# A change to a kernel

A Trainium2 kernel in Tile. Each change is traced through the code before it is run; then its result is given, and at the end why.

## The reference

~~~python
import math
import jax, jax.numpy as jnp
from jax import lax
import numpy as np
D_MODEL = 2048
BATCH = 1
SEQ = 256
DEPTH = 1
DEC_BATCH = 8
DEC_SEQ = 8
PAST_LEN = 2048
PAGE_SIZE = 128
RET_WIDTH = D_MODEL // 2
SGU_WIDTH = D_MODEL - RET_WIDTH
RET_HEADS = 8
RET_DK = RET_WIDTH // RET_HEADS
RET_DV = RET_WIDTH // RET_HEADS
SGU_GROUPS = 8
SGU_CH = SGU_WIDTH // SGU_GROUPS
CHUNK = 128
D_FF = 4 * D_MODEL
IN_WIDTH = 4 * RET_WIDTH + 2 * SGU_WIDTH
ROPE_THETA = 10000.0
EPS = 1e-6
kernel_name = "hybrid_retention_sgu_decoder_step"
def rmsnorm(x, g):
    xf = x.astype(jnp.float32)
    y = xf * lax.rsqrt(jnp.mean(xf * xf, axis=-1, keepdims=True) + EPS) * g.astype(jnp.float32)
    return y.astype(x.dtype)
def layernorm(x, g, b):
    xf = x.astype(jnp.float32)
    mu = jnp.mean(xf, axis=-1, keepdims=True)
    var = jnp.mean(jnp.square(xf - mu), axis=-1, keepdims=True)
    y = (xf - mu) * lax.rsqrt(var + EPS)
    if g is not None:
        y = y * g.astype(jnp.float32) + b.astype(jnp.float32)
    return y.astype(x.dtype)
def rotary(x, pos):
    d = x.shape[-1]
    inv = 1.0 / (ROPE_THETA ** (jnp.arange(0, d, 2, dtype=jnp.float32) / d))
    ang = pos.astype(jnp.float32)[:, None] * inv[None, :]
    cos = jnp.cos(ang)[None, :, None, :]
    sin = jnp.sin(ang)[None, :, None, :]
    xf = x.astype(jnp.float32)
    x1, x2 = xf[..., : d // 2], xf[..., d // 2:]
    return jnp.concatenate([x1 * cos - x2 * sin, x1 * sin + x2 * cos], axis=-1)
def retention(q, k, v, s0, clen):
    B, L, H, _ = q.shape
    n = L // clen
    def chunks(t):
        return t.astype(jnp.float32).reshape(B, n, clen, H, t.shape[-1]).transpose(1, 0, 3, 2, 4)
    qc, kc, vc = chunks(q), chunks(k), chunks(v)
    lg = jnp.log(1.0 - jnp.power(2.0, -5.0 - jnp.arange(H, dtype=jnp.float32)))
    idx = jnp.arange(clen, dtype=jnp.float32)
    diff = idx[:, None] - idx[None, :]
    dmask = jnp.where(diff[None] >= 0, jnp.exp(jnp.maximum(diff, 0.0)[None] * lg[:, None, None]), 0.0)
    cross = jnp.exp((idx + 1.0)[None, :] * lg[:, None])
    sdec = jnp.exp((clen - 1.0 - idx)[None, :] * lg[:, None])
    cdec = jnp.exp(clen * lg)
    def step(S, inp):
        qb, kb, vb = inp
        scores = jnp.einsum('bhnd,bhmd->bhnm', qb, kb) * dmask[None]
        o = jnp.einsum('bhnm,bhme->bhne', scores, vb) \
            + jnp.einsum('bhnd,bhde->bhne', qb, S) * cross[None, :, :, None]
        S_new = S * cdec[None, :, None, None] \
            + jnp.einsum('bhmd,bhme->bhde', kb * sdec[None, :, :, None], vb)
        return S_new, o
    S, o = lax.scan(step, s0.astype(jnp.float32), (qc, kc, vc))
    o = o.transpose(1, 0, 3, 2, 4).reshape(B, L, H, vc.shape[-1])
    return o, S
def spatial_gate(vn, w_s, b_s, clen):
    B, L, _ = vn.shape
    n = L // clen
    vr = vn.reshape(B, n, clen, SGU_GROUPS, SGU_CH)
    tri = jnp.tril(jnp.ones((clen, clen), dtype=w_s.dtype))
    w = w_s[:, :clen, :clen] * tri[None]
    s = jnp.einsum('gts,bnsgc->bntgc', w, vr) + b_s[:, :clen].T[None, None, :, :, None]
    return s.reshape(B, L, SGU_WIDTH)
def hybrid_layer(x, c, pos, s0, w_ada, b_ada, g_pre_mix, g_post_mix, g_pre_ffn, g_post_ffn,
                 w_in, w_s, b_s, ln_g, ln_b, w_o, w_ff1, w_ff2):
    B, L, _ = x.shape
    dt = x.dtype
    mod = (jax.nn.silu(c.astype(jnp.float32)) @ w_ada.astype(jnp.float32) + b_ada.astype(jnp.float32)).astype(dt)
    sh1, sc1, gt1, sh2, sc2, gt2 = jnp.split(mod[:, None, :], 6, axis=-1)
    h = rmsnorm(x, g_pre_mix) * (1 + sc1) + sh1
    z = h @ w_in
    q, k, v, g, u, vs = jnp.split(z, np.cumsum([RET_WIDTH] * 4 + [SGU_WIDTH])[:].tolist(), axis=-1)
    q = rotary(q.reshape(B, L, RET_HEADS, RET_DK), pos)
    k = rotary(k.reshape(B, L, RET_HEADS, RET_DK), pos) * (RET_DK ** -0.5)
    v = v.reshape(B, L, RET_HEADS, RET_DV)
    clen = min(CHUNK, L)
    o, S = retention(q, k, v, s0, clen)
    o = layernorm(o, None, None).astype(dt).reshape(B, L, RET_WIDTH)
    ret_out = jax.nn.silu(g) * o
    u = jax.nn.gelu(u)
    vn = layernorm(jax.nn.gelu(vs), ln_g, ln_b)
    sgu_out = u * spatial_gate(vn, w_s, b_s, clen)
    m = jnp.concatenate([ret_out, sgu_out], axis=-1) @ w_o
    x = x + gt1 * rmsnorm(m, g_post_mix)
    h2 = rmsnorm(x, g_pre_ffn) * (1 + sc2) + sh2
    f = jnp.square(jax.nn.relu(h2 @ w_ff1)) @ w_ff2
    x = x + gt2 * rmsnorm(f, g_post_ffn)
    return x, S, vn
def setup_inputs(seed: int = 0) -> dict:
    key = jax.random.key(seed)
    ks = jax.random.split(key, 24)
    f32 = jnp.float32
    nrm = lambda k, shape, s: jax.random.normal(k, shape, f32) * s
    return {
        "x_prompt": nrm(ks[0], (BATCH, SEQ, D_MODEL), 1.0),
        "x_sample": nrm(ks[1], (DEC_BATCH, DEC_SEQ, D_MODEL), 1.0),
        "state_ret": nrm(ks[2], (DEPTH, DEC_BATCH, RET_HEADS, RET_DK, RET_DV), 0.1),
        "c_prompt": nrm(ks[3], (BATCH, D_MODEL), 1.0),
        "c_sample": nrm(ks[4], (DEC_BATCH, D_MODEL), 1.0),
        "w_ada": nrm(ks[5], (DEPTH, D_MODEL, 6 * D_MODEL), D_MODEL ** -0.5),
        "b_ada": nrm(ks[6], (DEPTH, 6 * D_MODEL), 0.02),
        "g_pre_mix": 1.0 + nrm(ks[7], (DEPTH, D_MODEL), 0.02),
        "g_post_mix": 1.0 + nrm(ks[8], (DEPTH, D_MODEL), 0.02),
        "g_pre_ffn": 1.0 + nrm(ks[9], (DEPTH, D_MODEL), 0.02),
        "g_post_ffn": 1.0 + nrm(ks[10], (DEPTH, D_MODEL), 0.02),
        "w_in": nrm(ks[11], (DEPTH, D_MODEL, IN_WIDTH), D_MODEL ** -0.5),
        "w_s": nrm(ks[12], (DEPTH, SGU_GROUPS, CHUNK, CHUNK), 0.5 * CHUNK ** -0.5),
        "b_s": 1.0 + nrm(ks[13], (DEPTH, SGU_GROUPS, CHUNK), 0.02),
        "ln_g": 1.0 + nrm(ks[14], (DEPTH, SGU_WIDTH), 0.02),
        "ln_b": nrm(ks[15], (DEPTH, SGU_WIDTH), 0.02),
        "w_o": nrm(ks[16], (DEPTH, RET_WIDTH + SGU_WIDTH, D_MODEL), (RET_WIDTH + SGU_WIDTH) ** -0.5),
        "w_ff1": nrm(ks[17], (DEPTH, D_MODEL, D_FF), D_MODEL ** -0.5),
        "w_ff2": nrm(ks[18], (DEPTH, D_FF, D_MODEL), D_FF ** -0.5),
    }
def reference(x_prompt, x_sample, state_ret, c_prompt, c_sample, w_ada, b_ada, g_pre_mix,
              g_post_mix, g_pre_ffn, g_post_ffn, w_in, w_s, b_s, ln_g, ln_b, w_o, w_ff1, w_ff2):
    pos_prompt = jnp.arange(SEQ, dtype=jnp.int32)
    pos_sample = PAST_LEN + jnp.arange(DEC_SEQ, dtype=jnp.int32)
    yp, ys = x_prompt, x_sample
    sp_list, ss_list, vs_list = [], [], []
    for l in range(DEPTH):
        w = (w_ada[l], b_ada[l], g_pre_mix[l], g_post_mix[l], g_pre_ffn[l], g_post_ffn[l],
             w_in[l], w_s[l], b_s[l], ln_g[l], ln_b[l], w_o[l], w_ff1[l], w_ff2[l])
        s0_prompt = jnp.zeros((BATCH, RET_HEADS, RET_DK, RET_DV), jnp.float32)
        yp, sp, _ = hybrid_layer(yp, c_prompt, pos_prompt, s0_prompt, *w)
        ys, ss, vn_s = hybrid_layer(ys, c_sample, pos_sample, state_ret[l], *w)
        sp_list.append(sp)
        ss_list.append(ss)
        vs_list.append(vn_s)
    state_ret_prompt = jnp.stack(sp_list)
    state_ret_sample = jnp.stack(ss_list)
    sgu_v_sample = jnp.stack(vs_list)
    return (yp, ys, state_ret_prompt, state_ret_sample, sgu_v_sample)
_drawn_inputs = setup_inputs
def setup_inputs(seed=0):
    import zlib
    import numpy as np
    out = dict(_drawn_inputs(seed))
    spreads = {}
    factors = {'g_post_mix': 15.0,
     'g_pre_ffn': 54.34,
     'g_post_ffn': 81.103,
     'b_s': 61.833,
     'ln_g': 24.243,
     'ln_b': 23.996}
    for name, (base, spread) in spreads.items():
        noise = np.random.default_rng([zlib.crc32(name.encode()), seed]).standard_normal(out[name].shape)
        drawn = base * np.exp(spread * noise) if base else spread * noise
        out[name] = __import__('jax').numpy.asarray(drawn.astype(out[name].dtype))
    for name, factor in factors.items():
        out[name] = (out[name] * factor).astype(out[name].dtype)
    return out
~~~

## The kernel

This version passes the check below.

~~~python
import math
from contextlib import ExitStack
import numpy as np
import concourse.bass as bass
from concourse import mybir
from concourse._compat import with_exitstack
F32 = mybir.dt.float32
F32R = mybir.dt.float32r
AF = mybir.ActivationFunctionType
ALU = mybir.AluOpType
P = 128
D = 2048
KB = D // P
TP = 256
NB = 8
NS = 8
TS = NB * NS
T = TP + TS
H = 8
DK = 128
PAST = 2048
FF = 4 * D
NC_FF = 4
EPS = 1e-6
NSLOT = 104
NRAW = 4
NHALF = 3
EXTRA_LAST = 16
EXTRA_G = 1
EXTRA_O = 1
GATE_AT = 14
WL_POOL = 2
NPOOL = 4
NY_PE = 0
NY_G = 4
CHUNKS = [1, 1, 2, 4, 8]
N_ORDER = [40 + i for i in range(8)]
for _h in range(8):
    N_ORDER += [_h, 8 + _h, 16 + _h]
U_ORDER = [32 + i for i in range(8)]
U_EARLY = True
if U_EARLY:
    N_ORDER += U_ORDER
    G_ORDER = [24 + i for i in range(8)]
else:
    G_ORDER = U_ORDER + [24 + i for i in range(8)]
ZT = len(N_ORDER)
def _per_piece(ci):
    return 8 if ci == 0 else 16 // CHUNKS[ci]
def _w_in_pieces():
    out, k0 = [], 0
    for ci, kc in enumerate(CHUNKS):
        nt = _per_piece(ci)
        for q in range(0, ZT, nt):
            out.append((list(range(k0, k0 + kc)), N_ORDER[q : q + nt]))
        k0 += kc
    return out + [(list(range(KB)), [t]) for t in G_ORDER]
def _ada_groups():
    pre, k0 = [], 0
    for kc in CHUNKS:
        if kc == 1:
            pre.append([KB + k0, k0])
        else:
            pre += [[KB + k, KB + k + 1, k, k + 1] for k in range(k0, k0 + kc, 2)]
        k0 += kc
    gt1 = [[2 * KB + 4 * q + j for j in range(4)] for q in range(4)]
    ffn = [[4 * KB + k, 4 * KB + k + 1, 3 * KB + k, 3 * KB + k + 1] for k in range(0, KB, 2)]
    gt2 = [[5 * KB + 4 * q + j for j in range(4)] for q in range(4)]
    return pre, gt1, ffn, gt2
@with_exitstack
def hybrid_step(ctx: ExitStack, tc, A, O):
    nc = tc.nc
    slots = ctx.enter_context(tc.tile_pool(name="slots", bufs=NSLOT))
    wp = ctx.enter_context(tc.tile_pool(name="wp", bufs=2))
    cp = ctx.enter_context(tc.tile_pool(name="cp", bufs=1))
    tp = ctx.enter_context(tc.tile_pool(name="tp", bufs=4))
    ps_acc = ctx.enter_context(tc.tile_pool(name="ps_acc", bufs=4, space=bass.MemoryType.PSUM))
    ps_ada = ctx.enter_context(tc.tile_pool(name="ps_ada", bufs=1, space=bass.MemoryType.PSUM))
    ps_sm = ctx.enter_context(tc.tile_pool(name="ps_sm", bufs=3, space=bass.MemoryType.PSUM))
    uid = [0]
    def nm(s):
        uid[0] += 1
        return f"{s}_{uid[0]}"
    def slot(s="z", dt=F32, shape=(P, T)):
        return slots.tile(list(shape), dt, tag="slot", name=nm(s))
    def small(s="sm"):
        return ps_sm.tile([P, 512], F32, tag="sm", name=nm(s))
    V, S, G, PE = nc.vector, nc.scalar, nc.gpsimd, nc.tensor
    ROT, LNB = V, G
    def tt(out, a, b, op, eng=None):
        (eng or V).tensor_tensor(out=out, in0=a, in1=b, op=op)
    def sam(t):
        return t[:, TP:T].rearrange("p (b s) -> p b s", b=NB)
    def smod(m, f):
        return m[:, f, 1:9].unsqueeze(2).broadcast_to([P, NB, NS])
    eps = cp.tile([P, 1], F32, name="eps")
    V.memset(eps, EPS)
    cT = cp.tile([P, KB, 9], F32, name="cT")
    S.dma_start(cT, A["c"])
    csil = cp.tile([P, KB, 32], F32, name="csil")
    V.memset(csil, 0.0)
    S.activation(csil[:, :, 0:9], cT, AF.Silu)
    warm = cp.tile([P, 1], F32, name="warm")
    S.activation(warm, csil[:, 0, 0:1], AF.Abs_reciprocal_sqrt, bias=eps)
    vec = cp.tile([P, 160], F32, name="vec")
    S.dma_start(vec, A["vec"])
    cst = cp.tile([P, A["cst"].shape[1]], F32, name="cst")
    S.dma_start(cst, A["cst"])
    ident = cst[:, 0:128]
    ones = cst[:, 128:256]
    sel = cst[:, 384:416]
    sdec = cst[:, 272:288]
    crs = cst[:, 288:352].rearrange("p (h s) -> p h s", h=H)
    bm = cst[:, 352:384].rearrange("p (q b) -> p q b", q=4)
    bada = vec[:, 0:96]
    gvec = [vec[:, 96 + 16 * i : 112 + 16 * i] for i in range(4)]
    b1 = cp.tile([P, 96], F32, name="b1")
    V.tensor_scalar_add(b1, bada, 1.0)
    A1, SH1, G1, A2, SH2, G2 = [
        cp.tile([P, KB, 9], F32, name=n) for n in ("A1", "SH1", "G1", "A2", "SH2", "G2")
    ]
    mods = [SH1, A1, G1, SH2, A2, G2]
    def rsqrt_(out, var, n):
        y, a = [slot("rq") if n == T else tp.tile([P, n], F32, tag=f"rq{n}", name=nm("rq")) for _ in range(2)]
        S.activation(y, var, AF.Abs_reciprocal_sqrt, bias=eps)
        V.scalar_tensor_tensor(out=a, in0=y, scalar=-0.5, in1=y, op0=ALU.mult, op1=ALU.mult)
        V.scalar_tensor_tensor(out=a, in0=var, scalar=EPS, in1=a, op0=ALU.add, op1=ALU.mult)
        V.scalar_tensor_tensor(out=out, in0=a, scalar=1.5, in1=y, op0=ALU.add, op1=ALU.mult)
    def mean_part(pm, q, first, last):
        PE.matmul(pm[:, :T], ones, q, start=first, stop=last)
    def mean_rsqrt(parts, pm=None):
        if pm is None:
            pm = small("pm")
            for i, q in enumerate(parts):
                mean_part(pm, q, i == 0, i == len(parts) - 1)
        r = slot("r")
        rsqrt_(r, pm[:, :T], T)
        return r
    ada_piece = [0]
    def ada_group(feats):
        ncol = P * len(feats)
        nk = 2048 // ncol
        acc = None
        for pc in range(KB // nk):
            w = wp.tile([P, 2048], F32, tag="raw", bufs=NRAW, name=nm("adaw"))
            nc.sync.dma_start(w, A["w_ada"][ada_piece[0]])
            ada_piece[0] += 1
            if acc is None:
                acc = ps_ada.tile([P, 512], F32, tag="ada", name=nm("ada"))
            for k in range(nk):
                kb = pc * nk + k
                j = kb % 4
                PE.matmul(
                    acc[32 * j : 32 * j + 32, :ncol],
                    csil[:, kb, :],
                    w[:, k * ncol : (k + 1) * ncol],
                    start=kb < 4,
                    stop=kb >= KB - 4,
                    tile_position=(0, 32 * j),
                )
            if pc == KB // nk - 1:
                nf = len(feats)
                part = wp.tile([P, 512], F32, tag="part", name=nm("part"))
                V.transpose(part[:, :ncol], acc[:, :ncol])
                pv = part[:, :ncol].rearrange("p (i q r) -> p i q r", i=nf, q=4)
                pt = small("adaT")
                for q in range(4):
                    PE.matmul(pt[32 * q : 32 * q + 32, : 9 * nf], sel, pv[:, :, q, 0:9], start=True, stop=True, tile_position=(0, 32 * q))
                for i, f in enumerate(feats):
                    six, kb = f // KB, f % KB
                    src = pt[:, 9 * i : 9 * i + 9]
                    dst = mods[six][:, kb, :]
                    if six in (0, 3):
                        V.tensor_scalar(dst, src, bada[:, f : f + 1], None, op0=ALU.add)
                    else:
                        sc = (b1 if six in (1, 4) else bada)[:, f : f + 1]
                        gi = {1: 0, 2: 1, 4: 2, 5: 3}[six]
                        V.tensor_scalar(dst, src, sc, gvec[gi][:, kb : kb + 1], op0=ALU.add, op1=ALU.mult)
            yield
    def ada_seq(groups):
        for g in groups:
            yield from ada_group(g)
    def steps(it, n):
        for _ in range(n):
            next(it, None)
    def load_w(src, ncol=KB, eng=None):
        w = wp.tile([P, 2048], F32, tag="raw", bufs=NRAW, name=nm("raw"))
        nc.sync.dma_start(w[:, : P * ncol], src)
        blocks = []
        for c0 in range(0, ncol, 8):
            n = P * min(8, ncol - c0)
            wh = wp.tile([P, 1024], F32R, tag="wh", bufs=NHALF, name=nm("wh"))
            wl = wp.tile([P, 1024], F32R, tag="wl", bufs=NHALF, name=nm("wl"))
            r = w[:, P * c0 : P * c0 + n]
            S.copy(wh[:, :n], r)
            tt(wl[:, :n], r, wh[:, :n].bitcast(F32), ALU.subtract, eng)
            for i in range(0, n, P):
                blocks.append((wh[:, i : i + P], wl[:, i : i + P]))
        return blocks
    def mm3(acc, w, a, start, stop):
        wh, wl = w
        ah, al = a
        PE.matmul(acc[:, :T], wh, ah, start=start, stop=False)
        PE.matmul(acc[:, :T], wh, al, start=False, stop=False)
        PE.matmul(acc[:, :T], wl, ah, start=False, stop=stop)
    def new_acc():
        return ps_acc.tile([P, 512], F32, tag="acc", name=nm("acc"))
    def split(src, eng=None):
        hi, lo = slot("hi", F32R), slot("lo", F32R)
        S.copy(hi, src)
        tt(lo, src, hi.bitcast(F32), ALU.subtract, eng)
        return hi, lo
    def modulate(xt, r, Am, Sm, f, eng=None):
        t = slot("mt")
        V.scalar_tensor_tensor(out=t[:, :TP], in0=xt[:, :TP], scalar=Am[:, f, 0:1], in1=r[:, :TP], op0=ALU.mult, op1=ALU.mult)
        eng = eng or G
        tt(t[:, TP:], xt[:, TP:], r[:, TP:], ALU.mult, eng)
        tt(sam(t), sam(t), smod(Am, f), ALU.mult, eng)
        tt(sam(t), sam(t), smod(Sm, f), ALU.add, eng)
        hi, lo = slot("hi", F32R), slot("lo", F32R)
        S.activation(hi[:, :TP], t[:, :TP], AF.Identity, bias=Sm[:, f, 0:1])
        S.copy(hi[:, TP:], t[:, TP:])
        hb = hi.bitcast(F32)
        V.scalar_tensor_tensor(out=lo[:, :TP], in0=t[:, :TP], scalar=Sm[:, f, 0:1], in1=hb[:, :TP], op0=ALU.add, op1=ALU.subtract)
        tt(lo[:, TP:], t[:, TP:], hb[:, TP:], ALU.subtract)
        return hi, lo
    k0s = [sum(CHUNKS[:i]) for i in range(len(CHUNKS))]
    g_pre, g_gt1, g_ffn, g_gt2 = _ada_groups()
    ada_a, ada_b = ada_seq(g_pre), ada_seq(g_gt1 + g_ffn)
    ada_c = ada_seq(g_gt2)
    x = [slot("x") for _ in range(KB)]
    for i in range(KB):
        (G if i % 3 == 2 else nc.sync).dma_start(x[i], A["x"][i])
    sqx = []
    for i in range(KB):
        sq = slot("sq")
        if i % 2 == 0:
            S.activation(sq, x[i], AF.Square)
            sqx.append(sq)
        else:
            tt(sq, x[i], x[i], ALU.mult)
            tt(sqx[-1], sqx[-1], sq, ALU.add)
            if i % 4 == 3:
                tt(sqx[-2], sqx[-2], sqx[-1], ALU.add)
                sqx.pop()
    r1 = mean_rsqrt(sqx)
    steps(ada_a, 2 * CHUNKS[0])
    gateT = [None] * 8
    rope = {}
    sg = {}
    def sgu_loads():
        def ld(n, cols, src, rows=P):
            t = slot(n)
            nc.sync.dma_start(t[:rows, :cols], src)
            return t
        sg["lng"] = [ld("lng", 256, A["ln_g"][j].partition_broadcast(P)) for j in range(4)]
        sg["lnb"] = [ld("lnb", 256, A["ln_b"][j].partition_broadcast(P)) for j in range(4)]
        sg["tri"] = ld("tri", 192, A["tri"])
        sg["ws"] = [ld("ws", 256, A["w_s"][j]) for j in range(4)]
        sg["wss"] = [ld("wss", 256, A["w_ss"][j], TS) for j in range(2)]
        sg["bs"] = [ld("bs", 256, A["b_s"][j].partition_broadcast(P)) for j in range(4)]
        for n in ("cos", "sin"):
            rope[n] = ld(n, T, A[n])
    def sgu(vs):
        lng, lnb, tri = sg["lng"], sg["lnb"], sg["tri"]
        for j in range(4):
            w = sg["ws"][j][:, :256].rearrange("p (g t) -> p g t", g=2)
            tt(w, w, tri[:, :P].unsqueeze(1).broadcast_to([P, 2, P]), ALU.mult, G)
        for j in range(2):
            w = sg["wss"][j][:TS, :256].rearrange("p (g t) -> p g t", g=4)
            tt(w, w, tri[:TS, P : P + TS].unsqueeze(1).broadcast_to([TS, 4, TS]), ALU.mult, G)
        for j in range(8):
            S.activation(vs[j], vs[j], AF.Gelu_apprx_tanh)
        rows = [P, P, TS]
        gv = [[slot("gv") for _ in range(4)] for _ in range(3)]
        st = [tp.tile([P, 4, 6], F32, tag="st", name=nm("st")) for _ in range(3)]
        mv = cp.tile([P, 3, 2], F32, name="sgu_mv")
        V.memset(mv, 1.0)
        rs = cp.tile([P, 3], F32, name="sgu_rs")
        for t in range(3):
            n = rows[t]
            for j in range(4):
                pt = small("gvT")
                for e in range(2):
                    PE.transpose(pt[:n, P * e : P * (e + 1)], vs[2 * j + e][:, P * t : P * t + n], ident)
                S.copy(gv[t][j][:n, :256], pt[:n, :256])
                V.bn_stats(st[t][:n, j, :], gv[t][j][:n, :256])
            V.bn_aggr(mv[:n, t, :], st[t][:n])
        rsqrt_(rs, mv[:, :, 1], 3)
        for t in (2, 0, 1):
            n = rows[t]
            for j in range(4):
                g = gv[t][j][:n, :256]
                V.tensor_scalar(g, g, mv[:n, t, 0:1], rs[:n, t : t + 1], op0=ALU.subtract, op1=ALU.mult)
                tt(g, g, lng[j][:n, :256], ALU.mult, G)
                tt(g, g, lnb[j][:n, :256], ALU.add, LNB)
                if t == 2:
                    nc.sync.dma_start(O["v"][j], g)
        sg["gv"] = gv
    def sgu_gate():
        gv = sg.pop("gv")
        for j in range(4):
            ws, wss, bs = sg["ws"][j], sg["wss"][j // 2], sg["bs"][j]
            for e in range(2):
                pg = small("gate")
                cs = slice(P * e, P * (e + 1))
                for t in range(2):
                    PE.matmul(pg[:, P * t : P * (t + 1)], gv[t][j][:, cs], ws[:, cs], start=True, stop=True)
                PE.matmul(pg[:, TP:T], gv[2][j][:TS, cs], wss[:TS, TS * (2 * (j % 2) + e) : TS * (2 * (j % 2) + e + 1)], start=True, stop=True)
                gt = slot("gate")
                tt(gt[:, :TP].rearrange("p (c t) -> p c t", c=2), pg[:, :TP].rearrange("p (c t) -> p c t", c=2),
                   bs[:, cs].unsqueeze(1).broadcast_to([P, 2, P]), ALU.add)
                tt(sam(gt), pg[:, TP:T].rearrange("p (b s) -> p b s", b=NB),
                   bs[:, P * e : P * e + NS].unsqueeze(1).broadcast_to([P, NB, NS]), ALU.add)
                gateT[2 * j + e] = gt
    def rot(q):
        sw = slot("sw")
        S.copy(sw[0:64, :], q[64:128, :])
        S.copy(sw[64:128, :], q[0:64, :])
        tt(q, q, rope["cos"], ALU.mult)
        tt(sw, sw, rope["sin"], ALU.mult, ROT)
        tt(q, q, sw, ALU.add)
    oT = [None] * 8
    q_pad = [cp.tile([P, 272], F32, name=f"q_pad{i}") for i in range(2)]
    s_pad = [cp.tile([P, P], F32, name=f"s_pad{i}") for i in range(2)]
    for t in q_pad + s_pad:
        G.memset(t, 0.0)
    def ijs(a):
        return a.rearrange("p (i j s) -> p i j s", i=2, j=4)
    def rows_ijs(a):
        return a.rearrange("p (j c) -> p j c", j=4)[:, :, 0:16].rearrange("p j (i s) -> p i j s", i=2)
    def ret_pair(qkv, pr, o, mv):
        kts, vts = slot("kts"), slot("vts")
        os_ = slot("os")
        s0s, qs = [], []
        for e in range(2):
            h = 2 * pr + e
            q, k, v = qkv[e]
            rot(q)
            rot(k)
            s0 = [slot("s0") for _ in range(4)]
            for i in range(4):
                nc.sync.dma_start(s0[i][:, :256], A["s0"][h, i])
            dm = slot("dm")
            nc.sync.dma_start(dm, A["dmask"][h])
            rw = slice(64 * e, 64 * e + 64)
            c0 = TP if e == 0 else TP - 64
            nr = 64 if e == 0 else 128
            pv = small("pv")
            for t in range(2):
                PE.transpose(pv[:, P * t : P * (t + 1)], v[:, P * t : P * (t + 1)], ident)
            PE.transpose(pv[:nr, 256:384], v[:, c0:T], ident)
            vt = slot("vt")
            V.tensor_copy(vt[:, :256], pv[:, :256])
            V.tensor_copy(vts[rw, :128], pv[rw, 256:384])
            pk = small("pk")
            for t in range(2):
                PE.transpose(pk[:, P * t : P * (t + 1)], k[:, P * t : P * (t + 1)], ident)
            PE.transpose(pk[:nr, 256:384], k[:, c0:T], ident)
            kt = slot("kt")
            for t in range(2):
                S.activation(kt[:, P * t : P * (t + 1)], pk[:, P * t : P * (t + 1)], AF.Copy, scale=sdec[:, 2 * h + t : 2 * h + t + 1])
            S.copy(kts[rw, :128], pk[rw, 256:384])
            sc = small("sc")
            PE.matmul(sc[:, 0:256], k[:, 0:128], q[:, 0:256], start=True, stop=True)
            PE.matmul(sc[:, 256:384], k[:, 128:256], q[:, 128:256], start=True, stop=True)
            PE.matmul(sc[:nr, 384:448], k[:, c0:T], q[:, TP:T], start=True, stop=True)
            sT, sT1, sp = slot("sT"), slot("sT1"), s_pad[pr % 2]
            tt(sT[:, :256], sc[:, :256], dm[:, :256], ALU.mult)
            tt(sT1[:, :128], sc[:, 256:384], dm[:, :128], ALU.mult)
            tt(rows_ijs(sp[rw, :]), ijs(sc[rw, 384:448]), ijs(dm[rw, TP:T]), ALU.mult)
            qp = q_pad[e]
            tt(qp[:].rearrange("p (i r) -> p i r", i=2)[:, :, 0:128].rearrange("p i (j c) -> p i j c", j=4)[:, :, :, 0:8],
               ijs(q[:, TP:T]), crs[:, h, :].unsqueeze(1).unsqueeze(1).broadcast_to([P, 2, 4, NS]), ALU.mult)
            po = small("po")
            PE.matmul(po[:, 0:128], sT[:, 0:128], vt[:, 0:128], start=True, stop=True)
            PE.matmul(po[:, 128:256], sT[:, 128:256], vt[:, 0:128], start=True, stop=False)
            PE.matmul(po[:, 128:256], sT1[:, 0:128], vt[:, 128:256], start=False, stop=True)
            PE.matmul(po[:, 256:384], sp[rw, :], vts[rw, :128], start=True, stop=False)
            for i in range(2):
                for j in range(4):
                    b = 4 * i + j
                    PE.matmul(po[32 * j : 32 * j + 32, 256:384], qp[:, 128 * i + 32 * j : 128 * i + 32 * j + 32],
                              s0[b // 2][:, P * (b % 2) : P * (b % 2) + P], start=False, stop=i == 1, tile_position=(0, 32 * j))
            later.append((h, kt, vt))
            o[h] = slot("o")
            S.copy(o[h][:, :256], po[:, :256])
            S.copy(os_[:, P * e : P * (e + 1)], po[:, 256:384])
            s6 = tp.tile([P, 3, 6], F32, tag="st6", name=nm("st6"))
            m_ = mv[:, h % 4]
            for t in range(2):
                V.bn_stats(s6[:, t, :], o[h][:, P * t : P * (t + 1)])
                V.bn_aggr(m_[:, t, :], s6[:, t, :])
            V.bn_stats(s6[:, 2, :], os_[:, P * e : P * (e + 1)])
            V.bn_aggr(m_[:, 2, :], s6[:, 2, :])
            s0s.append(s0)
        for i in range(4):
            ve = slot("ve")
            tt(ve[:, :256].rearrange("p (b e) -> p b e", b=2), vts[:, :128].unsqueeze(1).broadcast_to([P, 2, P]),
               bm[:, pr, 2 * i : 2 * i + 2].unsqueeze(2).broadcast_to([P, 2, P]), ALU.mult, G)
            pns = [small("pn") for _ in range(2)]
            for e in range(2):
                rw = slice(64 * e, 64 * e + 64)
                PE.matmul(pns[e][:, :256], kts[rw, :128], ve[rw, :256], start=True, stop=True)
            for e in range(2):
                h = 2 * pr + e
                g8 = float((1.0 - 2.0 ** (-5.0 - h)) ** NS)
                sb = s0s[e][i][:, :256]
                V.scalar_tensor_tensor(out=sb, in0=sb, scalar=g8, in1=pns[e][:, :256], op0=ALU.mult, op1=ALU.add)
                nc.sync.dma_start(O["ss"][h, i], sb)
        return os_
    later = []
    def prompt_state():
        h, kt, vt = later.pop(0)
        pp = small("pp")
        for t in range(2):
            PE.matmul(pp[:, :P], kt[:, P * t : P * (t + 1)], vt[:, P * t : P * (t + 1)], start=t == 0, stop=t == 1)
        st = slot("stp")
        S.copy(st[:, :P], pp[:, :P])
        nc.sync.dma_start(O["sp"][h], st[:, :P])
    def ret_norm(hs, o, oss, mv):
        rs = tp.tile([P, 12], F32, tag="rs12", name=nm("rs12"))
        rsqrt_(rs, mv[:].rearrange("p h t c -> p (h t) c")[:, :, 1], 12)
        for h in hs:
            os_ = oss[(h % 4) // 2]
            pt = small("oT")
            for t in range(3):
                src = o[h][:, P * t : P * (t + 1)] if t < 2 else os_[:, P * (h % 2) : P * (h % 2) + P]
                i = 3 * (h % 4) + t
                V.tensor_scalar(src, src, mv[:, h % 4, t, 0:1], rs[:, i : i + 1], op0=ALU.subtract, op1=ALU.mult)
                PE.transpose(pt[:, P * t : P * (t + 1)], src, ident)
            ot = slot("oT")
            S.copy(ot[:, :TP], pt[:, :TP])
            V.tensor_copy(ijs(ot[:, TP:]), rows_ijs(pt[:, 256:384]))
            oT[h] = ot
    z = {}
    hx = []
    pend = {"o": {}, "oss": [], "mv": None}
    mix = [None] * KB
    def mix_u(j, src):
        a = slot("act")
        S.activation(a, src, AF.Gelu_apprx_tanh)
        tt(a, a, gateT[j], ALU.mult)
        mix[8 + j] = split(a)
    def mix_g(j, src):
        a = slot("act")
        S.activation(a, src, AF.Silu)
        tt(a, a, oT[j], ALU.mult)
        mix[j] = split(a)
    def after_tile(ti):
        if ti == 7:
            sgu([z.pop(t) for t in N_ORDER[:8]])
        elif ti == GATE_AT:
            sgu_gate()
        elif ti >= 32:
            mix_u(ti - 32, z.pop(N_ORDER[ti]))
        elif ti > 7 and (ti - 8) % 6 == 5:
            pr = (ti - 8) // 6
            qkv = [[z.pop(c * 8 + 2 * pr + e) for c in range(3)] for e in range(2)]
            if pr % 2 == 0:
                pend["o"], pend["oss"] = {}, []
                pend["mv"] = tp.tile([P, 4, 3, 2], F32, tag="mv", bufs=2, name=nm("mv"))
            pend["oss"].append(ret_pair(qkv, pr, pend["o"], pend["mv"]))
            if pr % 2 == 1:
                ret_norm([2 * pr - 2, 2 * pr - 1, 2 * pr, 2 * pr + 1], pend["o"], pend["oss"], pend["mv"])
    pieces = _w_in_pieces()
    offs = [0]
    for ks, ts_ in pieces:
        offs.append(offs[-1] + P * P * len(ks) * len(ts_))
    def w_in_piece(i):
        ks, ts_ = pieces[i]
        n = len(ks) * len(ts_)
        return load_w(A["w_in"][offs[i] : offs[i + 1]].rearrange("(p c) -> p c", p=P), n, G if i < WL_POOL else V)
    piece = 0
    for ci, kc in enumerate(CHUNKS):
        k0 = k0s[ci]
        last = ci == len(CHUNKS) - 1
        for k in range(k0, k0 + kc):
            hx.append(modulate(x[k], r1, A1, SH1, k, V if ci == 0 else G))
        if last:
            sgu_loads()
        nt = _per_piece(ci)
        npc = -(-ZT // nt)
        extra = 2 * CHUNKS[ci + 1] if not last else EXTRA_LAST
        done = 0
        for g in range(npc):
            w = w_in_piece(piece)
            piece += 1
            want = extra * (g + 1) // npc
            steps(ada_b if last else ada_a, want - done)
            done = want
            for t in range(min(nt, ZT - g * nt)):
                ti = g * nt + t
                f = N_ORDER[ti]
                acc = new_acc()
                for k in range(kc):
                    mm3(acc, w[t * kc + k], hx[k0 + k], k == 0, k == kc - 1)
                if ci == 0:
                    z[f] = slot("z")
                    if ti % 3 == 2:
                        V.tensor_copy(z[f], acc[:, :T])
                    else:
                        S.copy(z[f], acc[:, :T])
                elif kc <= 2 and ti % 2 == 0:
                    tmp = slot("zt")
                    S.copy(tmp, acc[:, :T])
                    tt(z[f], z[f], tmp, ALU.add, G)
                else:
                    tt(z[f], z[f], acc[:, :T], ALU.add)
                if last:
                    after_tile(ti)
    for gi, f in enumerate(G_ORDER):
        w = w_in_piece(piece)
        piece += 1
        steps(ada_b, EXTRA_G)
        acc = new_acc()
        for k in range(KB):
            mm3(acc, w[k], hx[k], k == 0, k == KB - 1)
        (mix_u if f >= 32 else mix_g)(f % 8, acc[:, :T])
    def project(name, base, n, act, order, first4, extra, done, w0=None):
        m = 0
        while m < n:
            if m == 0 and first4:
                accs = [new_acc() for _ in range(4)]
                for pc in range(4):
                    w = w0 if w0 and pc == 0 else load_w(A[name][base + pc])
                    extra()
                    for kk in range(4):
                        k = order[4 * pc + kk]
                        for i in range(4):
                            mm3(accs[i], w[4 * kk + i], act[k], pc == 0 and kk == 0, pc == 3 and kk == 3)
                for i in range(4):
                    done(i, accs[i])
                m = 4
                continue
            w = load_w(A[name][base + m])
            extra()
            acc = new_acc()
            for i in range(KB):
                k = order[i]
                mm3(acc, w[k], act[k], i == 0, i == KB - 1)
            done(m, acc)
            m += 1
    xs = [None] * KB
    gm = [None] * KB
    sums = {}
    def add_sq(key, src, final):
        sq = slot("sq")
        S.activation(sq, src, AF.Square)
        if key not in sums:
            sums[key] = [sq]
        elif final:
            sums[key].append(sq)
        else:
            tt(sums[key][0], sums[key][0], sq, ALU.add, G)
    def scale_by(src, Gm, f):
        t = slot("gm")
        V.tensor_scalar(t[:, :TP], src[:, :TP], Gm[:, f, 0:1], None, op0=ALU.mult)
        tt(sam(t), src[:, TP:T].rearrange("p (b s) -> p b s", b=NB), smod(Gm, f), ALU.mult)
        return t
    def done_o(m, acc):
        add_sq("m", acc[:, :T], m == KB - 1)
        gm[m] = scale_by(acc, G1, m)
        xs[m] = slot("x")
        nc.sync.dma_start(xs[m], A["x"][m])
    ks_o = list(range(8, 16)) + list(range(8))
    nat = list(range(KB))
    project("w_o", 0, KB, mix, ks_o, True, lambda: steps(ada_b, EXTRA_O), done_o)
    w0 = load_w(A["w_ff1"][0])
    rm = mean_rsqrt(sums["m"])
    x1 = xs
    pm1 = small("pm")
    for f in list(range(KB - NPOOL, KB)) + list(range(KB - NPOOL)):
        e = V if f < KB - NPOOL else G
        tt(gm[f], gm[f], rm, ALU.mult, e)
        tt(xs[f], xs[f], gm[f], ALU.add, e)
        if e is G:
            tt(gm[f], x1[f], x1[f], ALU.mult, G)
        else:
            S.activation(gm[f], x1[f], AF.Square)
            if f % 4 == 3:
                steps(ada_b, 1)
            if f % 3 == 2:
                for _ in range(2):
                    prompt_state()
    for f in range(KB):
        mean_part(pm1, gm[f], f == 0, f == KB - 1)
    r2 = mean_rsqrt(None, pm1)
    steps(ada_b, 100)
    h2 = [modulate(x1[f], r2, A2, SH2, f) for f in range(KB)]
    facc = [None] * KB
    for c in range(NC_FF):
        act = [None] * KB
        def done_1(m, acc):
            rl, a = slot("rl"), slot("a")
            S.activation(rl, acc[:, :T], AF.Relu)
            tt(a, rl, rl, ALU.mult, G)
            act[m] = split(a)
        project("w_ff1", 16 * c, KB, h2, nat, c == 0, lambda: steps(ada_c, 1) if c < 2 else None, done_1, w0 if c == 0 else None)
        def done_2(m, acc):
            if c == 0:
                facc[m] = slot("f")
                S.copy(facc[m], acc[:, :T])
                return
            tt(facc[m], facc[m], acc[:, :T], ALU.add)
            if c == NC_FF - 1:
                add_sq("f", facc[m], m == KB - 1)
                facc[m] = scale_by(facc[m], G2, m)
        project("w_ff2", 16 * c, KB, act, nat, False, lambda: None, done_2)
    rf = mean_rsqrt(sums["f"])
    sums_pe = {}
    for f in range(NY_PE):
        sums_pe[f] = new_acc() if f < 4 else small("y")
        PE.matmul(sums_pe[f][:, :T], ident, x1[f], start=True, stop=False)
    for f in list(range(KB - NY_G, KB)) + list(range(KB - NY_G)):
        e = G if f >= KB - NY_G else V
        tt(facc[f], facc[f], rf, ALU.mult, e)
        if f in sums_pe:
            PE.matmul(sums_pe[f][:, :T], ident, facc[f], start=False, stop=True)
            S.copy(x1[f], sums_pe[f][:, :T])
            nc.sync.dma_start(O["y"][f], x1[f])
        else:
            tt(facc[f], facc[f], x1[f], ALU.add, e)
            (S if f % 2 else nc.sync).dma_start(O["y"][f], facc[f])
def _consts():
    f4 = np.float32
    inv = f4(1.0) / (10000.0 ** (np.arange(0, DK, 2) / DK)).astype(f4)
    pos = np.concatenate([np.arange(TP), np.tile(PAST + np.arange(NS), NB)]).astype(f4)
    ang = (inv[:, None] * pos[None, :]).astype(f4)
    cos = np.concatenate([np.cos(ang)] * 2, 0).astype(f4)
    sin = np.concatenate([-np.sin(ang), np.sin(ang)], 0).astype(f4)
    gam = 1.0 - 2.0 ** (-5.0 - np.arange(H, dtype=np.float64))
    sc = DK ** -0.5
    dm = np.zeros((H, P, T))
    m, n = np.arange(P)[:, None], np.arange(TP)[None, :]
    sb, ss = np.divmod(np.arange(TS), NS)
    same = (sb[:, None] == sb[None, :]) & (ss[None, :] >= ss[:, None])
    for h in range(H):
        dm[h, :, :TP] = np.where(n >= m, gam[h] ** np.maximum(n - m, 0), 0.0) * sc
        blk = np.where(same, gam[h] ** np.maximum(ss[None, :] - ss[:, None], 0), 0.0) * sc
        dm[h, :TS, TP:] = blk
        dm[h, TS:, TP:] = blk
    cst = np.zeros((P, 416))
    cst[:, 0:128] = np.eye(P)
    cst[:, 128:256] = 1.0 / D
    cst[:, 384:416] = np.tile(np.eye(32), (4, 1))
    for h in range(H):
        for t in range(2):
            cst[:, 272 + 2 * h + t] = gam[h] ** (TP - 1 - (P * t + np.arange(P))) * sc
        cst[:, 288 + 8 * h : 296 + 8 * h] = gam[h] ** (np.arange(NS) + 1.0)
    for pr in range(4):
        for b in range(NB):
            for e in range(2):
                col = np.where(sb == b, gam[2 * pr + e] ** (NS - 1.0 - ss), 0.0) * sc
                cst[64 * e : 64 * e + 64, 352 + 8 * pr + b] = col
    tri = np.zeros((P, 192))
    tri[:, :P] = np.arange(P)[None, :] >= np.arange(P)[:, None]
    tri[:TS, P:] = same
    return {"cos": cos, "sin": sin, "dmask": dm.astype(f4), "cst": cst.astype(f4), "tri": tri.astype(f4)}
def _layout(i):
    g = {k: np.asarray(v) for k, v in i.items()}
    f = np.ascontiguousarray
    r = _consts()
    x = np.concatenate([g["x_prompt"].reshape(TP, D), g["x_sample"].reshape(TS, D)], 0)
    r["x"] = f(x.T).reshape(KB, P, T)
    c = np.concatenate([g["c_prompt"].reshape(1, D), g["c_sample"].reshape(NB, D)], 0)
    r["c"] = f(c.T.reshape(KB, P, 9).transpose(1, 0, 2))
    vecs = [g["b_ada"], g["g_pre_mix"], g["g_post_mix"], g["g_pre_ffn"], g["g_post_ffn"]]
    r["vec"] = f(np.concatenate([v.reshape(-1, P) for v in vecs], 0).T)
    r["ln_g"] = f(g["ln_g"].reshape(4, 256))
    r["ln_b"] = f(g["ln_b"].reshape(4, 256))
    ws = g["w_s"][0]
    r["w_s"] = f(ws.transpose(2, 0, 1).reshape(P, 4, 256).transpose(1, 0, 2))
    wss = np.tile(ws[:, :NS, :NS].transpose(2, 0, 1), (NB, 1, NB))
    r["w_ss"] = f(wss.reshape(TS, 2, 256).transpose(1, 0, 2))
    r["b_s"] = f(g["b_s"].reshape(4, 256))
    s0 = g["state_ret"][0].reshape(4, 2, H, DK, DK)
    r["s0"] = f(s0.transpose(2, 0, 3, 1, 4).reshape(H, 4, P, 256))
    wa = g["w_ada"][0].reshape(KB, P, 96, P)
    out = []
    for gr in sum(_ada_groups(), []):
        nk = 16 // len(gr)
        blk = wa[:, :, gr, :].reshape(KB // nk, nk, P, len(gr) * P)
        out.append(blk.transpose(0, 2, 1, 3).reshape(KB // nk, P, 2048))
    r["w_ada"] = f(np.concatenate(out, 0))
    wi = g["w_in"][0].reshape(KB, P, 48, P)
    out = []
    for ks, ts_ in _w_in_pieces():
        out.append(wi[ks][:, :, ts_, :].transpose(1, 2, 0, 3).reshape(-1))
    r["w_in"] = f(np.concatenate(out, 0))
    def full(w, order, first4):
        k, n = w.shape
        w4 = w.reshape(KB, P, n // P, P)
        out = w4.transpose(2, 1, 0, 3).reshape(n // P, P, 2048).copy()
        if first4:
            for pc in range(4):
                ks = order[4 * pc : 4 * pc + 4]
                out[pc] = w4[ks][:, :, :4, :].transpose(1, 0, 2, 3).reshape(P, 2048)
        return out
    nat = list(range(KB))
    r["w_o"] = f(full(g["w_o"][0], list(range(8, 16)) + list(range(8)), True))
    r["w_ff1"] = f(full(g["w_ff1"][0], nat, True))
    w2 = g["w_ff2"][0]
    r["w_ff2"] = f(np.concatenate([full(w2[D * c : D * (c + 1)], nat, False) for c in range(NC_FF)], 0))
    return r
_OUTS = {
    "y": (KB, P, T),
    "sp": (H, P, P),
    "ss": (H, 4, P, 256),
    "v": (4, TS, 256),
}
def kernel(**inputs):
    import concourse.bacc as _bacc
    import concourse.tile as _tile
    from concourse.bass_utils import run_bass_kernel_spmd as _run
    nc = _bacc.Bacc("TRN2", target_bir_lowering=False, num_devices=1)
    arrays, A, O = {}, {}, {}
    for name, a in _layout(inputs).items():
        arrays[f"in_{name}_dram"] = a
        A[name] = nc.dram_tensor(f"in_{name}_dram", a.shape, mybir.dt.from_np(a.dtype), kind="ExternalInput").ap()
    for name, shape in _OUTS.items():
        O[name] = nc.dram_tensor(f"out_{name}_dram", shape, F32, kind="ExternalOutput").ap()
    with _tile.TileContext(nc) as tc:
        hybrid_step(tc, A, O)
    r = _run(nc, [arrays], core_ids=[0])
    o = {k: np.asarray(r.results[0][f"out_{k}_dram"]) for k in _OUTS}
    y = o["y"].reshape(D, T).T
    yp = np.ascontiguousarray(y[:TP]).reshape(1, TP, D)
    ys = np.ascontiguousarray(y[TP:]).reshape(NB, NS, D)
    sp = o["sp"].reshape(1, 1, H, DK, DK)
    ss = o["ss"].reshape(H, 4, P, 2, P).transpose(1, 3, 0, 2, 4).reshape(1, NB, H, DK, DK)
    v = o["v"].transpose(1, 0, 2).reshape(1, NB, NS, 1024)
    return yp, ys, np.ascontiguousarray(sp), np.ascontiguousarray(ss), np.ascontiguousarray(v)
~~~

## The check

Each version is built for the chip and then run in the instruction-level simulator with its race detector on. The run must end, and the outputs must be finite and agree with the reference within bounds. A version can fail by a data race, a semaphore race, a deadlock, NaN or inf, wrong values, a read of memory that it has not written, or a refusal by the build. The simulator fills memory that was never written with NaN and refuses most reads of bytes that still belong to an earlier tile. Tile gives a tile its slot at its first write; tiles of one tag take their slots in the order in which the code first writes them, while other ready work may be reordered; a deadlock over slots is found when the kernel is built.

## Change 1, to the kernel above

~~~diff
--- before.py
+++ after.py
@@ -28,9 +28,9 @@
 EXTRA_LAST = 16
 EXTRA_G = 1
 EXTRA_O = 1
-GATE_AT = 14
-WL_POOL = 2
-NPOOL = 4
+GATE_AT = 17
+WL_POOL = 3
+NPOOL = 5
 NY_PE = 0
 NY_G = 4
 CHUNKS = [1, 1, 2, 4, 8]
~~~

### Trace

1. Hunks, in order.
   - `GATE_AT = 17`: moves the `sgu_gate()` call in `after_tile`. It touches tag "sm" PSUM tiles, "slot" tiles `gt`, and the `gv`, `ws`, `wss`, `bs` reads.
   - `WL_POOL = 3`: the engine for the `wl` subtraction of piece 2 in `w_in_piece`. It touches tags "raw", "wh" and "wl".
   - `NPOOL = 5`: the engine split and the branch taken in the loop over `gm`/`xs` after `rm`. It also touches whatever is called inside that branch.

2. GATE_AT: does 17 collide with another arm of `after_tile`? The retention arm needs `(ti - 8) % 6 == 5`, which gives ti = 13, 19, 25, 31. For 17, (17-8)%6 = 3, so the gate arm displaces nothing. Tile 14 gives 0, so it now falls through with no work. `gateT` is first read by `mix_u` at ti 32, long after 17. `sg["gv"]` is set at ti 7. All readers still follow their writers.

3. GATE_AT and slots: is more held at once? In the last chunk kc = 8, so tiles 14 to 17 take `tt(z[f], z[f], acc[:, :T], ALU.add)`, with no `zt` slot. `after_tile(15)` and `after_tile(16)` do nothing, and `ada_group` draws on "raw", "ada", "part" and "sm", never on "slot". So no "slot" tile is first written between the old place and the new one, and the order of slot requests is the same. In "sm" (3 buffers) a few `adaT` tiles may now come before the gate's `pg` tiles. Each `adaT` is read by the `V.tensor_scalar` calls of its own group and then freed, so no circular hold arises.

4. WL_POOL: the piece with i = 2 is in chunk 0 (kc = 1, nt = 8, 40/8 = 5 pieces). Its n is 8 blocks, so 1024 columns. The call becomes `tt(wl[:, :n], r, wh[:, :n].bitcast(F32), ALU.subtract, eng)` with eng = G. All operands are SBUF: `w` comes from the DMA and `wh` from `S.copy` just before. The Trainium skill's GPSIMD page bars only PSUM for that engine, and elementwise `tensor_tensor` is one of its operations. Consumers in `mm3` read `wl` through tracked tiles. This closes.

5. NPOOL, engine side: the list is now f = 11..15, then 0..10. For f = 11 the three operations go to G: `gm[11]` times `rm`, add into `xs[11]`, square into `gm[11]`. All are SBUF slots (`rm` is `slot("r")`, `gm` is from `scale_by`), so GpSimd may touch them. `mean_part` later reads `gm[11]`, written on either path.

6. NPOOL, branch side: what else hangs on the V branch? Two things sit under `else`:
   `if f % 4 == 3: steps(ada_b, 1)` and
   `if f % 3 == 2: for _ in range(2): prompt_state()`.
   Before: f = 0..11 is in the branch, f % 3 == 2 at 2, 5, 8, 11, so 4 x 2 = 8 calls. After: f = 0..10, hits at 2, 5, 8, so 6 calls.

7. Is the missing pair made up elsewhere? `later.append((h, kt, vt))` runs once per head, in ret_pair order 0..7, so `later` gets 8 entries. `prompt_state` pops from the front and has no other call site in the printed code. Entries for h = 6 and h = 7 remain in the list at the end. `nc.sync.dma_start(O["sp"][h], st[:, :P])` is the only write to `O["sp"]`, so `sp[6]` and `sp[7]` are never written.

8. The lost `steps(ada_b, 1)` at f = 11: the later `steps(ada_b, 100)` drains the generator before `h2` reads A2 and SH2. Harmless.

9. Do the two leftover entries block anything? `kt` of heads 6 and 7 is written and not read again, so its release depends on its write alone. `vt` still has its `po` matmul reads. Both slots are freed earlier than before, and two `stp` slots and two `pp` banks fewer are asked for. No deadlock follows.

10. How the hole shows: `kernel` returns `o["sp"]` reshaped as `state_ret_prompt`, two heads of which (2 x 128 x 128 values) were never stored. The check fills unwritten memory with NaN, so these heads should come back NaN. Were the output buffer zeroed by the runner, they would be finite and wrong; the printed code does not show the runner. No on-chip instruction reads those bytes, so a read refusal is less likely.

11. Weighing: GATE_AT and WL_POOL close. NPOOL = 5 certainly drops the prompt states of heads 6 and 7 on every schedule. The forecast is a completed run whose `state_ret_prompt` output is non-finite, with wrong finite values second.

Verdict before the run: it produces NaN or inf (chance of passing: 2 in 100).

### Result

The version produced NaN or inf.

~~~text
output 0 (1, 256, 2048): relative error 1.857e-06 (under 2e-2 is asked for); farthest at (0, 108, 1964): 372.5699768066406 for 372.5712890625
output 1 (8, 8, 2048): relative error 1.440e-06 (under 2e-2 is asked for); farthest at (3, 6, 804): -2.278003692626953 for -2.278759002685547
output 2 (1, 1, 8, 128, 128): relative error nan (under 2e-2 is asked for); farthest at (0, 0, 6, 0, 0): nan for 1.595679521560669; 32768 of 131072 elements are not finite
output 3 (1, 8, 8, 128, 128): relative error 7.997e-07 (under 2e-2 is asked for); farthest at (0, 4, 2, 106, 13): 3.8888912200927734 for 3.888895034790039
output 4 (1, 8, 8, 1024): relative error 7.791e-07 (under 2e-2 is asked for); farthest at (0, 5, 4, 496): 113.12366485595703 for 113.1231460571289
~~~

## Trying a fix

Step 7 found this fault. Output 2 first fails at head 6, and 32768 non-finite elements are 2 x 128 x 128: heads 6 and 7. A repair must empty `later`; draining it after the loop does so for any `NPOOL`.

~~~diff
--- before.py
+++ after.py
@@ -584,4 +584,6 @@
                 for _ in range(2):
                     prompt_state()
+    while later:
+        prompt_state()
     for f in range(KB):
         mean_part(pm1, gm[f], f == 0, f == KB - 1)
~~~

Six calls in the loop and two in the drain store all eight heads. The two late `pp` and `stp` tiles come before the first write of `pm1`, where the starting kernel's calls at f = 11, last in its list, also stood. The request order in tags "slot" and "sm" is therefore nearly the original one, with the same totals. The other four outputs already agree, so a second hidden fault is unlikely. Chance of passing: 96 in 100.

The patched version passed the check.

The run confirms that the drain stores all eight heads with all three constants kept; the patched version was not run on a chip. The patch cures the fault, adds no order between engines, and gives up only the place of two calls inside the loop. The try's words "for any `NPOOL`" are too wide: with `NPOOL` at 0 or 1 the V branch also reaches f = 14, so the loop makes ten calls for eight entries and `later.pop(0)` fails on an empty list before the drain is reached. The drain makes up missing calls, not surplus ones.

## Why change 1 failed

The rule: each entry that `later.append((h, kt, vt))` queues needs one `prompt_state()` call, since that function holds the only store to `O["sp"]`. Before the change, f = 11 stayed in the V branch and gave the fourth pair of calls.

A chip would be harmed too: no instruction of the failing version stores those heads, so the returned state would be whatever memory held. The NaN itself is the simulator's fill.

The trace in hindsight. Step 6 decided it, by counting calls before and after, and step 7 closed it by finding no other caller and no other store to `O["sp"]`.

One remark in step 3 does not hold: no `adaT` tile comes before the gate's `pg` tiles that did not before. Between tiles 14 and 17 only the seventh step of `ada_b` runs (`want` goes from 6 to 7), and its groups of four pieces make `adaT` at the fourth and eighth steps. The step's finding of no circular hold stands.

Step 10 left open the output buffer's initial content, since the runner is not printed; the NaN settles that it was not zeroed. The agreement of the other four outputs supports the conclusions of steps 2 to 5 and step 8, and the completed run supports step 9's finding of no deadlock. The trace named no second fault, and the patched version's pass showed none.

To carry over. When a constant moves a loop's split between engines, list every side call nested in one branch and recount how often it runs against the number of entries queued for it, here `prompt_state()` against the eight entries of `later`.
